# A change to a kernel

A Trainium2 kernel in raw Bass. Each change is traced through the code before it is run; then its result is given, and at the end why.

## The inputs

From the reference program:

~~~python
D_MODEL = 1024
BATCH = 1
SEQ = 1024
DEPTH = 1
A_HEADS = 4
A_QK_DIM = 64
A_WIDTH = A_HEADS * 2 * A_QK_DIM
Q_BLOCK = 128
N_BUCKETS = 32
MAX_DISTANCE = 128
B_HEADS = 4
B_HEAD_DIM = 64
B_WIDTH = B_HEADS * B_HEAD_DIM
B_DECAY_LORA = 64
B_AAA_LORA = 64
B_GATE_LORA = 128
B_LNX_EPS = 64e-5
C_GROUPS = 4
C_GROUP_DIM = 64
C_WIDTH = C_GROUPS * C_GROUP_DIM
CHUNK = 128
A_COLS = 3 * A_WIDTH
B_COLS = 3 * B_WIDTH + B_DECAY_LORA + B_AAA_LORA + B_GATE_LORA
C_COLS = 2 * C_WIDTH
IN_COLS = A_COLS + B_COLS + C_COLS
MIX_WIDTH = A_WIDTH + B_WIDTH + C_WIDTH
N_EXPERTS = 64
TOP_K = 8
N_GROUPS = 8
TOPK_GROUPS = 4
EXPERTS_PER_GROUP = N_EXPERTS // N_GROUPS
D_EXPERT = 256
D_SHARED = 256
ROUTED_SCALE = 2.5
EXPERT_BLOCK = 256
RMS_EPS = 1e-6
kernel_name = 'hybrid_diffattn_rwkv7_gmlp_moe_block'
~~~

The reference program's inputs, by name, type and shape:

~~~text
x: float32 [1, 1024, 1024]
c: float32 [1, 1024]
w_ada: float32 [1, 1024, 6144]
b_ada: float32 [1, 6144]
norm_pre_mix: float32 [1, 1024]
norm_post_mix: float32 [1, 1024]
norm_pre_ffn: float32 [1, 1024]
norm_post_ffn: float32 [1, 1024]
w_in: float32 [1, 1024, 3072]
w_out: float32 [1, 1024, 1024]
rel_bias_table: float32 [32, 4]
diff_lambda: float32 [1, 4, 64]
diff_subln: float32 [1, 128]
rwkv_mu: float32 [1, 1024]
rwkv_w0: float32 [1, 256]
rwkv_w2: float32 [1, 64, 256]
rwkv_a0: float32 [1, 256]
rwkv_a2: float32 [1, 64, 256]
rwkv_g2: float32 [1, 128, 256]
rwkv_k_k: float32 [1, 256]
rwkv_k_a: float32 [1, 256]
rwkv_r_k: float32 [1, 4, 64]
rwkv_lnx_g: float32 [1, 256]
rwkv_lnx_b: float32 [1, 256]
gmlp_ln_g: float32 [1, 256]
gmlp_ln_b: float32 [1, 256]
gmlp_w_s: float32 [1, 4, 128, 128]
gmlp_b_s: float32 [1, 4, 128]
router_w: float32 [1, 1024, 64]
router_bias: float32 [1, 64]
exp_w1: float32 [1, 64, 1024, 256]
exp_w3: float32 [1, 64, 1024, 256]
exp_w2: float32 [1, 64, 256, 1024]
shared_w1: float32 [1, 1024, 256]
shared_w3: float32 [1, 1024, 256]
shared_w2: float32 [1, 256, 1024]
~~~

## The kernel

This version passes the check below. Parts that the changes do not touch are left out, as marked.

~~~python
import concourse.bass as bass
from concourse import mybir
from contextlib import ExitStack
import math
import numpy as np
F32 = mybir.dt.float32
F32R = mybir.dt.float32r
ALU = mybir.AluOpType
ACT = mybir.ActivationFunctionType
AX = mybir.AxisListType
P = 128
D = 1024
S = 1024
NT = S // P
KC = D // P
BANK = 512
AH, AQK = 4, 64
AW = AH * 2 * AQK
BH, BD = 4, 64
BW = BH * BD
CG, CD = 4, 64
CW = CG * CD
A_COLS, B_COLS = 3 * AW, 3 * BW + 64 + 64 + 128
RMS_EPS = 1e-6
LN_EPS = 1e-5
# ... lines 26 to 33 left out
        self.eng, self.sem, self.n = eng, sem, 0
    def then(self, ins):
        self.n += 1
        ins.then_inc(self.sem, 1)
        self.eng.wait_ge(self.sem, self.n)
# ... lines 39 to 42 left out
def project(nc, io, dr, keep):
# ... lines 44 to 46 left out
    RING = 6
    HALF = 2 * D
    GELU_AT = lambda t: 5 + 4 * t
    ADA_AT = [u for u in range(5, 6 * UNITS) if u % 5 in (0, 2, 4)][:2 * KC]
    with ExitStack() as ctx:
        sb = lambda n, s, dt=F32: ctx.enter_context(nc.sbuf_tensor(n, s, dt))
        spent = keep["spent"]
        def sem(n):
            spent.append(ctx.enter_context(nc.semaphore(n)))
            return spent[-1]
        hT = [sb(f"hT_{n}", [P, KC, S], F32R) for n in ("high", "low")]
        hT_at = (nc.sbuf_base + 31) // 32 * 32 - 2 * KC * S * 4
        w_at = hT_at + 2 * KC * S * 4
# ... lines 60 to 62 left out
        acc = [sb(f"ada_sum{j}", [P, HALF]) for j in range(2)]
        ln_g, ln_b, b_s = sb("ln_g", [P, CW]), sb("ln_b", [P, CW]), sb("b_s", [P, CG])
        w_s, w_sT = sb("w_s", [P, CG, P]), sb("w_sT", [P, CG, P])
        zt, yc = sb("zt", [P, 2 * CW]), sb("yc", [P, CW])
        pb_tile = [sb(f"pb_tile{j}", [P, BANK]) for j in range(2)]
        stack, cols = sb("stack", [88, P]), sb("stack_T", [P, 88])
        e_col, cond, one = sb("e_col", [P, KC]), sb("cond", [P, KC]), sb("one_col", [P, 1])
        scale, shift = sb("scale_col", [P, KC]), sb("shift_col", [P, KC])
        mod, modT = sb("mod_col", [P, 4 * KC]), sb("mod_rows", [4 * KC, P])
        xs, st = sb("x_stats", [P, 3, NT]), sb("z_stats", [P, 5])
        bank = [ctx.enter_context(nc.psum_tensor(f"pbank{n}", [P, BANK], F32)) for n in range(8)]
        ps_s, ps_m = bank[6], bank[7]
# ... lines 75 to 82 stand in the diff
        flat_at = BIAS_AT + AH * 2 * P * 4
        table_b = nc.alloc_sbuf_tensor_at("table_b", [N_BUCKETS + 1, AH, P], F32, offset=BIAS_AT)
        oh = nc.alloc_sbuf_tensor_at("onehot", [N_BUCKETS + 1, 3 * P], F32, offset=flat_at)
        table = nc.alloc_sbuf_tensor_at("table", [N_BUCKETS + 1, AH], F32, offset=flat_at + 3 * P * 4)
        full = [acc[0][:, n * BANK:(n + 1) * BANK] for n in range(KC // 2)]
        h_bank = lambda b, k: bank[4 + k % 4] if b else bank[k]
        bias_rows = acc[0][:, 0:AH * 3 * P].rearrange("p (h n) -> p h n", h=AH)
        v_tile = keep["v"]
        mix_mu = v_tile[:, 0:2, :].rearrange("p t n -> p (t n)")
# ... lines 92 to 104 stand in the diff
        wsT_mm, wsT_done = sem("wsT_mm"), sem("wsT_done")
        arg_ready, e_ready, var_in, v_rstd, v_ready, sv_mm, yc_ready, yc_out = (sem(n) for n in (
            "arg_ready", "e_ready", "var_in", "v_rstd", "v_ready", "sv_mm", "yc_ready", "yc_out"))
        act_step, dve_step = sem("act_step"), sem("dve_step")
# ... lines 109 to 112 left out
        w_view = io["w_in"][0].rearrange("(k p) n -> p k n", p=P)
        pieces = [slice(2 * i, 2 * i + 2) for i in range(4)]
        block = ctx.enter_context(nc.Block())
# ... lines 116 to 126 stand in the diff
            def load_group(g):
                for i, k in enumerate(pieces):
# ... lines 129 to 136 stand in the diff
            load_group(1)
            def store_own(i):
                t = i % UNITS
# ... lines 140 to 144 left out
            sp.wait_ge(x_mm, 2 * KC)
            sp.dma_start(mix_mu, io["rwkv_mu"][0:1, :].partition_broadcast(P)).then_inc(mu_in, 16)
            for u in range(6 * UNITS):
                if u % UNITS == 1 and UNITS <= u < 5 * UNITS:
                    sp.wait_ge(proj_mm, u - 1)
                    load_group(u // UNITS + 1)
                if PB0 * UNITS < u <= (PB1 + 1) * UNITS:
                    store_own(u - 1 - PB0 * UNITS)
# ... lines 153 to 159 stand in the diff
            sp.dma_start(dr["rows"][0, HALF:].rearrange("(n p) -> n p", p=P), modT[:]).then_inc(rows_out, 16)
            sp.wait_ge(bias_rows_ready, AH)
            sp.dma_start(dr["bias_by_dist"].rearrange("h p n -> p h n"), bias_rows).then_inc(bias_rows_out, 16)
            sp.wait_ge(bias_rows_out, 16)
            by_dist = dr["bias_by_dist"]
            for h in range(AH):
                src = bass.AP(by_dist.tensor, h * P * 3 * P + P - 1, [[3 * P - 1, P], [1, 2 * P]])
                sp.dma_start(keep["bias"][:, h, :], src).then_inc(bias_in, 16)
# ... lines 168 to 171 left out
            sp.wait_ge(rows_out, 16)
        @block.gpsimd
# ... lines 174 to 180 stand in the diff
                t = i % UNITS
                after = i if t == UNITS - 1 else i + 1
                for k in (i, after):
                    pool.wait_ge(own_out[k % 3], 16 * (k // 3 + 1))
                pool.wait_ge(pb_read, i + 1)
                n = P - 1 if t == UNITS - 1 else P
                pool.dma_start(dr["mixed"][t * P + 1:t * P + 1 + n, mixed_cols(i)], pb_prev[i % 5][0:n, :], accum_op=ALU.add).then_inc(prev_out[i % 5], 16)
            pool.wait_ge(x_mm, KC)
            load_ada(0)
            load_ada(1)
            for u in range(6 * UNITS):
                if 0 <= u - 10 < 2 * UNITS:
                    add_prev(u - 10)
                if u in ADA_AT[:-2]:
                    load_ada(ADA_AT.index(u) + 2)
            for j in range(5):
                pool.wait_ge(prev_out[j], 16 * len(range(j, 2 * UNITS, 5)))
        @block.scalar
        def _(act):
            load_exp_and_ln(nc, act)
            step = Steps(act, act_step)
            act.wait_ge(c_low, 1)
            act.activation(e_col[:], e_col[:], ACT.Exp, scale=-1.0).then_inc(c_exp, 1)
# ... lines 204 to 228 stand in the diff
                    return
                act.wait_ge(proj_mm, u + 1)
                src = bank[u % RING]
                if g == Z:
                    act.copy(z[:, n, :], src[:]).then_inc(proj_read, 1)
                elif g == V:
# ... lines 235 to 238 left out
                    elif n >= 3:
                        act.wait_ge(prev_out[n - 3], 16 * len(range(n - 3, 2 * UNITS, 5)))
# ... lines 241 to 247 stand in the diff
                    if g == Q:
                        act.mul(dst, src[:], AQK ** -0.5).then_inc(proj_read, 1)
                    else:
                        act.copy(dst, src[:]).then_inc(proj_read, 1)
            for u in range(6 * UNITS):
                g, n = u // UNITS, u % UNITS
                if n % 2 == 1 and g < 5:
                    if g >= 1 and n == 1:
                        act.wait_ge(proj_mm, g * UNITS)
                    split(g + 1, n // 2)
                evacuate(u)
                t, at = divmod(u - GELU_AT(0), 4)
                if 0 <= t < NT and at == 0:
                    act.wait_ge(arg_ready, t + 1)
                    act.activation(zt[:], zt[:], ACT.Exp, scale=-1.0).then_inc(e_ready, 1)
                if 0 <= t < NT and at == 1:
                    act.wait_ge(var_in, t + 1)
                    step.then(act.activation(zt[:, 0:CW], z[:, t, CW:2 * CW], ACT.Square, accum_out=st[:, 2:3]))
                    step.then(act.activation(st[:, 3:4], st[:, 2:3], ACT.Ln, scale=1.0 / CW, bias=eps[:, 1:2]))
                    act.activation(st[:, 4:5], st[:, 3:4], ACT.Exp, scale=-0.5).then_inc(v_rstd, 1)
        @block.vector
# ... lines 269 to 274 stand in the diff
            c = cols[:, 80:88]
            dve.tensor_scalar(e_col[:], c, -80.0, None, ALU.max).then_inc(c_low, 1)
            dve.wait_ge(c_exp, 1)
            step.then(ts(e_col[:], e_col[:], 1.0, None, ALU.add))
            step.then(dve.reciprocal(e_col[:], e_col[:]))
            step.then(tt(cond[:], c, e_col[:], ALU.mult))
            def ada_add(part, k, src):
                a = acc[part % 2][:]
                if k == 0:
                    q = ts(a, src, cond[:, 0:1], None, ALU.mult)
# ... lines 285 to 307 stand in the diff
                for k in range(KC):
                    s = slice(b * BANK, (b + 1) * BANK)
                    dve.wait_ge(hT_high, b * KC + k + 1)
# ... lines 311 to 313 left out
                    else:
                        step.then(ts(zt[:], h_bank(b, k)[:], scale[:, k:k + 1], shift[:, k:k + 1], ALU.mult, ALU.add))
# ... lines 316 to 323 stand in the diff
                dve.wait_ge(proj_read, t + 1)
                step.then(tt(zt[:], z[:, t, :], z[:, t, :], ALU.mult))
                step.then(ts(zt[:], zt[:], GELU_3, GELU_1, ALU.mult, ALU.add))
                step.then(tt(zt[:], zt[:], z[:, t, :], ALU.mult))
                ts(zt[:], zt[:], -80.0, None, ALU.max).then_inc(arg_ready, 1)
            def gelu(t):
                v = z[:, t, CW:2 * CW]
                dve.wait_ge(e_ready, t + 1)
                step.then(ts(zt[:], zt[:], 1.0, None, ALU.add))
# ... lines 333 to 336 left out
                ts(v, v, st[:, 1:2], None, ALU.add).then_inc(var_in, 1)
# ... lines 338 to 350 left out
            def mix(u):
                i = u - PB0 * UNITS
                own, prev, src = pb_own[i % 3], pb_prev[i % 5], bank[u % RING][:]
# ... lines 354 to 360 left out
                tt(prev, src, mix_mu[:, mixed_cols(i)], ALU.mult).then_inc(pb_step, 1)
                dve.wait_ge(pb_step, i + 1)
                tt(own, src, prev, ALU.subtract).then_inc(pb_read, 1)
            for u in range(6 * UNITS):
# ... lines 365 to 367 left out
                if n % 2 == 1 and g < 5:
                    low(g + 1, n // 2)
                t, at = divmod(u - GELU_AT(0), 4)
# ... lines 371 to 377 stand in the diff
                if 0 <= t < NT and at == 1:
                    gelu(t)
                if 0 <= t < NT and at == 2:
                    normed(t)
                if u in ADA_AT:
# ... lines 383 to 389 stand in the diff
            dve.tensor_copy(table_b[:], table[:].unsqueeze(2).to_broadcast([N_BUCKETS + 1, AH, P])).then_inc(table_done, 1)
            def bias_of(h):
                dve.wait_ge(bias_mm, h + 1)
# ... lines 393 to 399 stand in the diff
            step.then(stt(m(2), m(2), 1.0, cols[:, 64:72], ALU.add, ALU.mult))
            tt(m(3), m(3), cols[:, 72:80], ALU.mult).then_inc(mod_ready, 1)
            for h in range(AH - 1):
                bias_of(h)
            dve.wait_ge(mod_T, 1)
            dve.tensor_copy(modT[:], ps_m[0:4 * KC, P:2 * P]).then_inc(rows_ready, 1)
            bias_of(AH - 1)
# ... lines 407 to 432 stand in the diff
                w = (w_high[g % 2], w_low[g % 2])
                if u in (1, 3):
                    for k in range(2 * u - 2, 2 * u + 2):
                        transpose_x(1, k)
                if u == 4:
                    pe.wait_ge(hT_low, 2 * KC)
# ... lines 439 to 446 left out
                for k in range(KC):
                    if u == 0:
                        pe.wait_ge(hT_low, k + 1)
                        if k % 2 == 0:
                            pe.wait_ge(low_done, k // 2 + 1)
                    for i, (a, b) in enumerate(PASSES):
                        if g < Q:
                            lhs, rhs = hT[a][:, k, n * P:(n + 1) * P], w[b][:, k, :]
                        else:
                            lhs, rhs = w[b][:, k, (n // 2) * P:(n // 2 + 1) * P], hT[a][:, k, (n % 2) * BANK:(n % 2 + 1) * BANK]
# ... lines 457 to 463 stand in the diff
                t, at = divmod(u + 1 - GELU_AT(0), 4)
                if 1 <= t <= NT and at == 0:
# ... lines 466 to 470 left out
                    for c in range(CG):
                        q = mm(ps_s[:, c * CD:(c + 1) * CD], w_sT[:, c, :], z[:, t - 1, CW + c * CD:CW + (c + 1) * CD], start=True, stop=True)
                    q.then_inc(sv_mm, 1)
                if u == 3 * UNITS - 1:
                    column_sums(1, ps_m, 0)
                if u == 5 * UNITS - 1:
                    column_sums(2, ps_m, 2 * KC)
                if u == 5 * UNITS + 3:
                    pe.wait_ge(mod_ready, 2)
                    pe.transpose(ps_m[0:4 * KC, P:2 * P], mod[:], ident[:]).then_inc(mod_T, 1)
                if 5 * UNITS <= u < 5 * UNITS + AH:
# ... lines 482 to 487 left out
                    mm(ps_s[:, 0:3 * P], table_b[:, h, :], oh[:], start=True, stop=True).then_inc(bias_mm, 1)
# ... lines 489 to 491 left out
def attend(nc, io, dr, keep):
    with ExitStack() as ctx:
# ... lines 494 to 496 left out
        def sem(n):
            spent.append(ctx.enter_context(nc.semaphore(n)))
            return spent[-1]
        ident, qT, kT, v, bias = keep["ident"], keep["qT"], keep["kT"], keep["v"], keep["bias"]
# ... lines 501 to 508 left out
        ps_long = ctx.enter_context(nc.psum_tensor("ps_long", [P, 2, S], F32))
        ps_short = ctx.enter_context(nc.psum_tensor("ps_short", [P, 2, S // 2], F32))
        ps_s = (ps_long, ps_short)
        ps_t, ps_o = (ctx.enter_context(nc.psum_tensor(n, [P, BANK], F32)) for n in ("ps_attnT", "ps_o"))
        consts_in, lam_dot, lam_exp, dve_step, act_step = (sem(n) for n in (
# ... lines 514 to 523 left out
        block = ctx.enter_context(nc.Block())
        @block.gpsimd
        def _(pool):
            for s in cleared:
                pool.sem_clear(s)
        @block.sync
        def _(sp):
            sp.dma_start(lp[:], io["diff_lambda"].rearrange("l a b -> l (a b)").partition_broadcast(P)).then_inc(consts_in, 16)
            sp.dma_start(gain[:], io["diff_subln"][0:1, :].partition_broadcast(P)).then_inc(consts_in, 16)
            rwkv_constants(nc, io, dr, keep, sp)
            for c in range(NT):
                sp.dma_start(mixed[c][:], dr["mixed"][c * P:(c + 1) * P, :]).then_inc(mixed_in, 16)
            for i, (h, n) in enumerate(ITEMS):
                sp.wait_ge(o_ready, i + 1)
                sp.dma_start(dr["ymix"][n * P:(n + 1) * P, h * P:(h + 1) * P], o[i % 2][:]).then_inc(o_out[i % 2], 16)
            for b in range(2):
                sp.wait_ge(o_out[b], 16 * (N // 2))
            sp.wait_ge(mixed_in, 16 * NT)
        @block.scalar
        def _(act):
# ... lines 544 to 560 left out
            def stats(i):
# ... lines 562 to 566 left out
                act.activation(s[:, 10:11], s[:, 9:10], ACT.Exp, scale=-0.5).then_inc(o_rstd, 1)
# ... lines 568 to 580 left out
        def _(dve):
            step = Steps(dve, dve_step)
            tt, ts, stt = dve.tensor_tensor, dve.tensor_scalar, dve.scalar_tensor_tensor
            dve.memset(keep["rwkv"]["wa2"][64:128, BW:], 0.0)
            dve.memset(keep["rwkv"]["wa2"][0:64, 0:BW], 0.0)
            def row_max(i):
# ... lines 587 to 594 left out
                dve.tensor_reduce(st[i % 4][:, 0:2], ps_s[i % 2][:, :, 0:L], AX.X, ALU.max, negate=True).then_inc(s_max, 1)
            def lambdas():
                dve.wait_ge(consts_in, 32)
# ... lines 598 to 605 left out
            def combine(i):
# ... lines 607 to 612 left out
                stt(a[:, 0:L], p[i % 2][1][:, 0:L], s[:, 4:5], p[i % 2][0][:, 0:L], ALU.mult, ALU.add).then_inc(a_ready, 1)
# ... lines 614 to 628 left out
        def _(pe):
# ... lines 630 to 667 left out
SUB = P // 2
# ... lines 669 to 685 left out
    for dst, src in ((k["wa0"][:, 0:BW], pr("rwkv_w0")), (k["wa0"][:, BW:], pr("rwkv_a0")),
                     (k["k_k"][:], pr("rwkv_k_k")), (k["k_a"][:], pr("rwkv_k_a")),
                     (k["r_k"][:], io["rwkv_r_k"].rearrange("l a b -> l (a b)").partition_broadcast(P)),
                     (k["lnx_g"][:], pr("rwkv_lnx_g")), (k["lnx_b"][:], pr("rwkv_lnx_b")),
                     (k["wa2"][64:128, 0:BW], io["rwkv_w2"][0]), (k["wa2"][0:64, BW:], io["rwkv_a2"][0]), (k["g2"][:], io["rwkv_g2"][0]),
                     (k["mask4"][:], io["c_mask4"]), (k["masks"][:], io["c_masks"]), (k["cum_m"][:], io["c_cum"]),
                     (k["halves_m"][:], io["c_halves"])):
        sp.dma_start(dst, src).then_inc(keep["rwkv_in"], 16)
def rwkv(nc, io, dr, keep):
    HALF = math.exp(-0.5)
    with ExitStack() as ctx:
# ... lines 697 to 699 left out
        def sem(n):
            spent.append(ctx.enter_context(nc.semaphore(n)))
            return spent[-1]
        bank = [ctx.enter_context(nc.psum_tensor(f"bank{n}", [P, BANK], F32)) for n in range(8)]
        ident = keep["ident"]
# ... lines 705 to 718 left out
        St, one = sb("state_sum", [P, 2, BD]), sb("one", [P, 1])
        y_out = [sem(f"y_out{j}") for j in range(2)]
        dve_step, act_step, pool_step, w_out_in, ready = (sem(n) for n in ("rwkv_dve_step", "rwkv_act_step", "rwkv_pool_step", "w_out_in", "rwkv_ready"))
# ... lines 722 to 735 left out
        half = lambda h: slice(64 * (h % 2), 64 * (h % 2) + 64)
# ... lines 737 to 753 left out
        block = ctx.enter_context(nc.Block())
        @block.sync
        def _(sp):
            sp.wait_ge(keep["rwkv_in"], 16 * 14)
            sp.sem_inc(ready, 1)
            def store(c):
                sp.wait_ge(y_ready, c + 1)
                sp.dma_start(dr["ymix"][c * P:(c + 1) * P, AW:AW + BW], chunk[c % 2].yo[:]).then_inc(y_out[c % 2], 16)
            sp.dma_start(keep["w_out"][:], io["w_out"][0].rearrange("(k p) n -> p k n", p=P)).then_inc(w_out_in, 16)
            for c in range(NT - 2):
                store(c)
            for t in range(2):
                sp.wait_ge(y_out[t], 16)
                sp.dma_start(keep["ymix_first"][t][:], dr["ymix"][t * P:(t + 1) * P, :]).then_inc(keep["ym_in"][t], 16)
            for c in range(NT - 2, NT):
                store(c)
            sp.wait_ge(w_out_in, 16)
            for j in range(2):
                sp.wait_ge(y_out[j], 16 * NT // 2)
        @block.gpsimd
        def _(pool):
# ... lines 775 to 805 left out
        def _(act):
# ... lines 807 to 812 left out
            def copy_pow(c, k, e):
                dst = (pow2, pow4, pow8, None, pow2, pow4)[k]
# ... lines 815 to 945 left out
        def _(dve):
            step = Steps(dve, dve_step)
            tt, ts, stt = dve.tensor_tensor, dve.tensor_scalar, dve.scalar_tensor_tensor
# ... lines 949 to 956 left out
            def add(c, k, e):
                w = chunk[c % 2]
                dst, src = (w.inv[:, heads(e), :], sums(e)) if k < 4 else (rhs_half(w, e), rhs_sums(e))
# ... lines 960 to 1025 left out
            def off_diagonal(c):
# ... lines 1027 to 1029 left out
                for e in range(2):
                    src = pair(bank[4 + e][:, 0:2 * SUB]).unsqueeze(1).to_broadcast([P, 2, 2, SUB])
# ... lines 1032 to 1122 left out
        def _(pe):
            mm = pe.matmul
# ... lines 1125 to 1232 left out
            def transpose_ops(c):
                w, ops = chunk[c % 2], operands_of[c % 3]
                pe.wait_ge(operands, c + 1)
                for a in range(2):
                    for x in range(2):
                        o = slice((2 * a + x) * P, (2 * a + x + 1) * P)
                        src = w.rhs[:, 0, a * P:(a + 1) * P] if x == 0 else ops[:, 0, a * P:(a + 1) * P]
# ... lines 1240 to 1242 left out
            def grams(c):
                w = chunk[c % 2]
                pe.wait_ge(opsT_ready, c + 1)
                for a in range(2):
                    for x in range(2):
                        at = (2 * a + x) * P
# ... lines 1249 to 1364 left out
def norm_route(nc, io, dr, keep):
    with ExitStack() as ctx:
        sb = lambda n, s, dt=F32: ctx.enter_context(nc.sbuf_tensor(n, s, dt))
        sem = lambda n: ctx.enter_context(nc.semaphore(n))
        cleared = keep["spent"]
        bank = [ctx.enter_context(nc.psum_tensor(f"rbank{n}", [P, BANK], F32)) for n in range(8)]
        ident, upper, w_out, seen, tab, lists = (keep[n] for n in ("ident", "upper", "w_out", "seen", "tab", "list_ids"))
# ... lines 1372 to 1374 left out
        post, scale, shift = sb("post_scale", [P, D]), sb("scale2", [P, D]), sb("shift2", [P, D])
        e_bias = sb("router_bias", [P, E])
        ones, strict, before = sb("ones", [P, P]), sb("strict", [P, P]), sb("group_before", [P, NG, NG])
# ... lines 1378 to 1388 left out
        consts_in, weights_in, zero_done, zero_out, dve_step, act_step = (sem(n) for n in (
# ... lines 1390 to 1405 left out
        block = ctx.enter_context(nc.Block())
        @block.sync
        def _(sp):
# ... lines 1409 to 1453 left out
        def _(pool):
            flat = dr["lists"].rearrange("r (n a) -> (r n) a", a=1)
            for s in cleared:
                pool.sem_clear(s)
            pool.wait_ge(lists_in, 16)
            pool.wait_ge(consts_in, 16 * 14)
            for t in range(NT):
                w = lane[t % 2]
                pool.wait_ge(pos_done, t + 1)
                pool.dma_start(dr["h2"][rows(t), D:], w.wt[:]).then_inc(W_out[t % 2], 16)
                for n in range(TOP_K):
                    pool.indirect_dma_start(flat, bass.IndirectOffsetOnAxis(ap=w.dest[:, n:n + 1], axis=0), ids[:, t:t + 1], None).then_inc(lists_out[t % 2], 16)
            pool.wait_ge(row_ready, 1)
            for j in range(2):
                pool.wait_ge(lists_out[j], nth(NT) * TOP_K)
            pool.indirect_dma_start(list_rows[:], None, dr["lists"], bass.IndirectOffsetOnAxis(ap=row[:], axis=0)).then_inc(rows_in, 16)
            pool.wait_ge(proj_mm, NT)
            for j in range(2):
                pool.wait_ge(W_out[j], nth(NT))
                pool.wait_ge(h2_out[j], nth(NT))
            for n in range(3):
                pool.wait_ge(idx_ready, n + 1)
                pool.indirect_dma_start(keep["xg"][n][:], None, dr["h2"], bass.IndirectOffsetOnAxis(ap=idx[n][:], axis=0),
                                         bounds_check=S - 1, oob_is_err=False).then_inc(keep["xg_in"][n], 16)
        @block.scalar
        def _(act):
            load_exp_and_ln(nc, act)
            step = Steps(act, act_step)
            eps = keep["eps"][:, 0:1]
# ... lines 1483 to 1547 left out
        def _(dve):
            step = Steps(dve, dve_step)
            tt, ts, stt = dve.tensor_tensor, dve.tensor_scalar, dve.scalar_tensor_tensor
# ... lines 1551 to 1694 left out
        def _(pe):
            mm = pe.matmul
# ... lines 1697 to 1810 left out
def experts(nc, io, dr, keep):
    I32 = mybir.dt.int32
    DE = D + E
    with ExitStack() as ctx:
        sb = lambda n, s, dt=F32: ctx.enter_context(nc.sbuf_tensor(n, s, dt))
        sem = lambda n: ctx.enter_context(nc.semaphore(n))
        pt = lambda n: ctx.enter_context(nc.psum_tensor(n, [P, BANK], F32))
        ident, tab, lists = keep["ident"], keep["tab"], keep["list_ids"]
# ... lines 1819 to 1841 left out
        w13_ready, w2_ready, dve_step = sem("w13_ready"), sem("w2_ready"), sem("e_dve_step")
# ... lines 1843 to 1845 left out
        x_mm, x_copied, xw_ready, up_mm, silu_done, act_ready, at_mm, aT_ready, dn_mm, y_ready, y_out, y_free = (
            sem(n) for n in ("x_mm", "x_copied", "xw_ready", "up_mm", "silu_done", "act_ready",
                             "at_mm", "aT_ready", "dn_mm", "y_ready", "e_y_out", "e_y_free"))
        TURNS = (BLOCKS + 3) // 4
        block = ctx.enter_context(nc.Block())
# ... lines 1851 to 1855 left out
        def _(sp):
            def load(e, s, turn, after):
                if after is not None:
                    sp.wait_ge(w_low, sp.value_load(tab[0:1, 3, bass.ds(after, 1)], min_val=4, max_val=4 * BLOCKS))
                if after is not None or s >= PREFETCHED:
                    load_up(sp, io, keep, e, s)
                if after is not None or s:
                    before = (s - 1) % SLOTS
                    sp.wait_ge(w2_in[before], turn * 32 + (32 if s else 0))
                    sp.sem_inc(w2_ready, 1)
                if after is not None:
                    sp.wait_ge(dn_mm, sp.value_load(tab[0:1, 2, bass.ds(after, 1)], min_val=1, max_val=BLOCKS) + 1)
                if after is not None or s >= PREFETCHED:
                    load_down(sp, io, keep, e, s)
                sp.wait_ge(w13_in[s], turn * 128 + 128)
                sp.sem_inc(w13_ready, 1)
            for s in range(SLOTS):
                load(s, s, 0, None)
            with sp.Fori(1, E // SLOTS) as i:
                for s in range(SLOTS):
                    load(i * SLOTS + s, s, i, i * SLOTS + s - SLOTS)
            sp.wait_ge(w2_in[SLOTS - 1], E // SLOTS * 32)
            sp.sem_inc(w2_ready, 1)
            for half in range(2):
                sp.wait_ge(w_low, sp.value_load(tab[0:1, 3, E - SLOTS + 1 + half:E - SLOTS + 2 + half], min_val=4, max_val=4 * BLOCKS))
                for t in range(4 * half, 4 * half + 4):
                    sp.dma_start(keep["x2"][half][:, t % 4, :], dr["x2"][t * P:(t + 1) * P, :]).then_inc(keep["x2_in"][half], 16)
            sp.wait_ge(dn_mm, sp.value_load(tab[0:1, 2, E - SLOTS + 1:E - SLOTS + 2], min_val=1, max_val=BLOCKS) + 1)
            sp.dma_start(keep["post2"][:], dr["rows"][:, 5 * D:6 * D].partition_broadcast(P)).then_inc(keep["post_in"], 16)
        @block.gpsimd
        def _(pool):
            nb = n_blocks(pool)
            pool.sem_inc(y_free, 3)
            def gather(n, j):
                pool.wait_ge(idx_ready, n + 1)
                pool.sem_inc(held, 1)
                pool.indirect_dma_start(xg[j][:], None, dr["h2"], bass.IndirectOffsetOnAxis(ap=idx[j][:], axis=0),
                                         bounds_check=S - 1, oob_is_err=False).then_inc(xg_in[j], 16)
            for j in range(2):
                pool.wait_ge(acc_out[j], 8 * NT)
            with pool.Fori(0, TURNS) as i:
                with pool.If(nb > i * 4):
                    for j in range(4):
                        b = i * 4 + j
                        pool.wait_ge(x_mm, b + 1)
                        pool.wait_ge(xw_ready, b + 1)
                        gather(b + 3, (j + 3) % 4)
                        pool.wait_ge(y_ready, b + 2)
                        pool.wait_ge(idx_ready, b + 5)
                        pool.sem_inc(held, 1)
                        pool.wait_ge(y_out, b * 16)
                        pool.sem_inc(y_free, 1)
                        pool.indirect_dma_start(dr["acc"], bass.IndirectOffsetOnAxis(ap=sidx[j][:], axis=0), y[j % 2][:], None,
                                                bounds_check=S - 1, oob_is_err=False, compute_op=ALU.add).then_inc(y_out, 16)
            pool.wait_ge(y_out, (nb + 3) // 4 * 64)
        @block.scalar
        def _(act):
# ... lines 1913 to 1918 left out
            def split(n, par, pieces):
                e, w = entry(act, 0, n, E - 1), entry(act, 1, n, SLOTS - 1)
                act.wait_ge(w13_ready, e + 1)
                for which, k in pieces:
                    act.copy(w13_s[par][0][:, which, k], w13[:, bass.ds(w, 1), which, k].squeeze(1)).then_inc(w_high, 1)
# ... lines 1924 to 1956 left out
        def _(dve):
# ... lines 1958 to 2008 left out
        def _(pe):
            nb = n_blocks(pe)
            pe.sem_inc(dn_mm, 1)
            def x_transpose(n, j, turn):
# ... lines 2013 to 2015 left out
                q.then_inc(x_mm, 1)
# ... lines 2017 to 2055 left out
def load_down(eng, io, keep, e, s):
    w2 = keep["w_experts"][:, s, 2 * KC * F:].rearrange("p (k d) -> p k d", k=FC)
    view = io["exp_w2"][0].rearrange("e (p k) d -> e p k d", p=P)[bass.ds(e, 1)].squeeze(0)
    for half in range(FC):
        eng.dma_start(w2[:, half], view[:, half, :]).then_inc(keep["w2_in"][s], 16)
def finish(nc, io, dr, keep, out):
    with ExitStack() as ctx:
        sb = lambda n, s: ctx.enter_context(nc.sbuf_tensor(n, s, F32))
        sem = lambda n: ctx.enter_context(nc.semaphore(n))
# ... lines 2065 to 2071 left out
        block = ctx.enter_context(nc.Block())
        @block.sync
        def _(sp):
            for t in range(NT):
                sp.dma_start(a[t][:], dr["acc"][t * P:(t + 1) * P, :]).then_inc(acc_in[t], 16)
            for t in range(NT):
                sp.wait_ge(sums, t + 1)
                sp.dma_start(out[0][t * P:(t + 1) * P, :], x2[t]).then_inc(outs, 16)
            sp.wait_ge(outs, 16 * NT)
        @block.scalar
        def _(act):
            load_exp_and_ln(nc, act)
            step = Steps(act, act_step)
            for t in range(NT):
                act.wait_ge(acc_in[t], 16)
                step.then(act.activation(junk[t % 2][:], a[t][:], ACT.Square, accum_out=st[:, t, 0:1]))
                step.then(act.activation(st[:, t, 1:2], st[:, t, 0:1], ACT.Ln, scale=1.0 / D, bias=keep["eps"][:, 0:1]))
                act.activation(st[:, t, 2:3], st[:, t, 1:2], ACT.Exp, scale=-0.5).then_inc(rstd, 1)
        @block.vector
        def _(dve):
            dve.wait_ge(keep["post_in"], 16)
            def times_post(t):
                dve.wait_ge(acc_in[t], 16)
                dve.tensor_tensor(ap[t][:], a[t][:], post[:], ALU.mult).then_inc(posted, 1)
            times_post(0)
            for t in range(NT):
                if t + 1 < NT:
                    times_post(t + 1)
                dve.wait_ge(keep["x2_in"][t // 4], 64)
                dve.wait_ge(posted, t + 1)
                dve.wait_ge(rstd, t + 1)
                dve.scalar_tensor_tensor(x2[t], ap[t][:], st[:, t, 2:3], x2[t], ALU.mult, ALU.add).then_inc(sums, 1)
# ... lines 2104 to 2108 left out
def constants():
# ... lines 2110 to 2114 left out
    lower, upper = s > t, s < t
    half = s // SUB == t // SUB
    sub = lambda x: x[:, 0:SUB] | x[:, SUB:P]
    block = s // 16 == t // 16
# ... lines 2119 to 2138 left out
        "c_halves": f(-math.exp(-0.5) * np.concatenate([s < SUB, s >= SUB], 1)),
    }
def build(nc, io, out, dr):
# ... lines 2142 to 2161 stand in the diff
            keep["bias"] = nc.alloc_sbuf_tensor_at("bias", [P, AH, 2 * P], F32, offset=BIAS_AT)
            project(nc, io, dr, keep)
            keep["rwkv_in"] = ctx.enter_context(nc.semaphore("rwkv_in"))
            at, keep["rwkv"] = RWKV_AT, {}
            for n, s in (("wa0", [P, 2 * BW]), ("k_k", [P, BW]), ("k_a", [P, BW]), ("r_k", [P, BW]), ("lnx_g", [P, BW]),
                         ("lnx_b", [P, BW]), ("wa2", [P, 2 * BW]), ("g2", [P, BW]), ("mask4", [P, 4, SUB]), ("masks", [P, 4, SUB]), ("cum_m", [P, P]),
                         ("halves_m", [P, 2])):
                keep["rwkv"][n] = nc.alloc_sbuf_tensor_at(n, s, F32, offset=at)
                at += 4 * math.prod(s[1:])
            keep["mixed"] = [nc.alloc_sbuf_tensor_at(f"p_mixed{j}", [P, B_COLS], F32, offset=MIXED_AT + j * B_COLS * 4) for j in range(NT)]
# ... lines 2172 to 2174 left out
        keep["tab"] = ctx.enter_context(nc.sbuf_tensor("tab", [1, 4, NB], mybir.dt.int32))
        keep["ym_in"] = [ctx.enter_context(nc.semaphore(f"ymix_in{j}")) for j in range(2)]
        keep["ymix_first"] = [nc.alloc_sbuf_tensor_at(f"ymix_first{j}", [P, D], F32, offset=YMIX_AT + j * D * 4) for j in range(2)]
        keep["idx_ready"] = ctx.enter_context(nc.semaphore("idx_ready"))
        keep["idx"] = [ctx.enter_context(nc.sbuf_tensor(f"idx{j}", [P, 1], mybir.dt.int32)) for j in range(4)]
        keep["xg_in"], keep["acc_out"] = ([ctx.enter_context(nc.semaphore(f"{n}{j}")) for j in range(m)] for n, m in (("xg_in", 4), ("acc_out", 2)))
        keep["xg"] = [nc.alloc_sbuf_tensor_at(f"gathered{j}", [P, D + E], F32, offset=XG_AT + j * (D + E) * 4) for j in range(4)]
        for n in ("w13_in", "w2_in"):
            keep[n] = [ctx.enter_context(nc.semaphore(f"{n}{s}")) for s in range(SLOTS)]
        keep["w_out"] = nc.alloc_sbuf_tensor_at("w_out", [P, KC, D], F32, offset=W_OUT_AT)
        rwkv(nc, io, dr, keep)
        keep["post_in"], keep["x2_in"] = ctx.enter_context(nc.semaphore("post_in")), [ctx.enter_context(nc.semaphore(f"x2_kept_in{n}")) for n in range(2)]
# ... lines 2187 to 2200 left out
def kernel(**inputs):
# ... lines 2202 to 2204 left out
    arrays, io = {}, {}
    for name, a in [(n, np.ascontiguousarray(inputs[n])) for n in _INS] + list(constants().items()):
        arrays[f"in_{name}"] = a
        io[name] = nc.dram_tensor(f"in_{name}", a.shape, mybir.dt.from_np(a.dtype), kind="ExternalInput").ap()
    out = nc.dram_tensor("out_x", (1, S, D), F32, kind="ExternalOutput").ap()
    dr = {
        "rows": nc.dram_tensor("rows", (1, 6 * D), F32).ap(),
        "mixed": nc.dram_tensor("mixed", (S, B_COLS), F32).ap(),
        "bias_by_dist": nc.dram_tensor("bias_by_dist", (AH, P, 3 * P), F32).ap(),
        "x2": nc.dram_tensor("x2", (S, D), F32).ap(),
        "h2": nc.dram_tensor("h2", (S + P, D + E), F32).ap(),
        "lists": nc.dram_tensor("lists", (E * LISTS + 1, P), F32).ap(),
        "acc": nc.dram_tensor("acc", (S + P, D), F32).ap(),
        "ymix": nc.dram_tensor("ymix", (S, D), F32).ap(),
# ... lines 2219 to 2222 left out
~~~

## The check

Each version is built for the chip and then run in the instruction-level simulator with its race detector on. The run must end, and the outputs must be finite and agree with the reference within bounds. A version can fail by a data race, a semaphore race, a deadlock, NaN or inf, wrong values, a read of memory that it has not written, or a refusal by the build. The simulator fills memory that was never written with NaN and refuses most reads of bytes that still belong to an earlier tile. The race detector takes semaphore waits and drains, with what follows from them, as order. Queue order serves between TensorE's matmuls and transposes, except in the row-tile case below; on another engine it does not order a compute instruction's write after an earlier compute instruction's read, whatever the distance. It also counts as data races, when nothing orders them, two engines on one PSUM bank and 32-partition quadrant, reads included; two matmuls from different row tiles of one tiling mode into one bank and quadrant; and two Pool instructions in which different Q7 cores both read or both write the same 16 partitions, the cores being counted from each operand's start partition. A wait on an engine's compute instruction covers its earlier compute instructions. Most reads of SBUF or PSUM bytes last written under another tensor's name are refused, padding included.

## Change 1, to the kernel above

~~~diff
--- before.py
+++ after.py
@@ -75,8 +75,8 @@
         flat = lambda x: x[:].rearrange("p a b -> p (a b)")
         quarter = lambda x, j: flat(x)[:, j * D:(j + 1) * D]
         x = [quarter(keep["qT"], t) for t in range(4)] + [quarter(keep["v"], t) for t in range(4)]
-        ada_first = [nc.alloc_sbuf_tensor_at(f"w_ada{n}", [P, HALF], F32, offset=at + n % 4 * HALF * 4)[:]
-                     for n, at in enumerate([w_at + 2 * KC * BANK * 4] * 4 + [hT_at] * 4)]
+        ada_first = [nc.alloc_sbuf_tensor_at(f"w_ada{n}", [P, HALF], F32, offset=hT_at + n * HALF * 4) for n in range(KC)]
+        SCALE, SHIFT = slice(D, HALF), slice(0, D)
         ada_slot = [flat(keep["qT"])[:, j * HALF:(j + 1) * HALF] for j in range(2)]
         z = keep["kT"][:].rearrange("p a b -> p (a b)").rearrange("p (t n) -> p t n", t=NT)
         ident, upper, eps = keep["ident"], keep["upper"], keep["eps"]
@@ -92,13 +92,13 @@
         pb_own, pb_prev = [pb_tile[0][:], pb_tile[1][:], v_tile[:, 2, :]], [v_tile[:, 3 + j, :] for j in range(5)]
         mixed_cols = lambda i: slice(i // UNITS * BANK, (i // UNITS + 1) * BANK)
         stack_in, consts_in = sem("stack_in"), sem("consts_in")
-        ada_in = [sem(f"ada_in{n}") for n in range(KC)]
+        ada_in = [[sem(f"ada_{half}_in{k}") for k in range(KC)] for half in ("scale", "shift")]
         slot_in = [nc.alloc_semaphore(name=f"ada_slot_in{n}") for n in range(2)]
         x_in = [sem(f"x_in{n}") for n in range(NT)]
         w_in = [[sem(f"w_in{j}_{i}") for i in range(4)] for j in range(2)]
         stack_T, cols_ready, c_low, c_exp, ones_ready = sem("stack_T"), sem("cols_ready"), sem("c_low"), sem("c_exp"), sem("ones_ready")
-        ada_sum, ada_mm, mod_ready, mod_T, rows_ready, rows_out = sem("ada_summed"), sem("ada_mm"), sem("mod_ready"), sem("mod_T"), sem("rows_ready"), sem("rows_out")
-        x_rstd, xn_ready, x_mm, hT_high, hT_low = sem("x_rstd"), sem("xn_ready"), sem("x_mm"), sem("hT_high_done"), sem("hT_low_done")
+        first_sum, ada_sum, ada_mm, mod_ready, mod_T, rows_ready, rows_out = sem("ada_first_summed"), sem("ada_summed"), sem("ada_mm"), sem("mod_ready"), sem("mod_T"), sem("rows_ready"), sem("rows_out")
+        x_rstd, xn_ready, x_mm, hT_high, hT_low = sem("x_rstd"), [sem(f"xn_ready{b}") for b in range(2)], sem("x_mm"), sem("hT_high_done"), sem("hT_low_done")
         high_done, low_done = sem("w_high_done"), sem("w_low_done")
         proj_mm, proj_read = sem("proj_mm"), sem("proj_read")
         pb_step, pb_read, own_out, prev_out = sem("pb_step"), sem("pb_read"), [sem(f"pb_own_out{j}") for j in range(3)], [nc.alloc_semaphore(name=f"pb_prev_out{j}") for j in range(5)]
@@ -116,11 +116,10 @@
         @block.sync
         def _(sp):
             rows = lambda name: io[name][0].rearrange("(n p) -> n p", p=P)
+            sp.dma_start(ident[:], io["c_ident"]).then_inc(stack_in, 16)
             for at, name, n in ((0, "b_ada", 48), (48, "norm_pre_mix", 8), (56, "norm_post_mix", 8), (64, "norm_pre_ffn", 8),
                                 (72, "norm_post_ffn", 8), (80, "c", 8)):
                 sp.dma_start(stack[at:at + n, :], rows(name)).then_inc(stack_in, 16)
-            for k in range(KC):
-                sp.dma_start(ada_first[k], io["w_ada"][0][k * P:(k + 1) * P, 0:HALF]).then_inc(ada_in[k], 16)
             def load_x(tiles):
                 for t in tiles:
                     sp.dma_start(x[t], io["x"][0][t * P:(t + 1) * P, :]).then_inc(x_in[t], 16)
@@ -129,8 +128,11 @@
                     sp.dma_start(w_raw[g % 2][:, k, :], w_view[:, k, COLS[g]:COLS[g] + BANK]).then_inc(w_in[g % 2][i], 16)
             load_x(range(4))
             load_group(0)
+            for n, part in enumerate((SCALE, SHIFT)):
+                for k in range(KC):
+                    sp.dma_start(ada_first[k][:, part], io["w_ada"][0][k * P:(k + 1) * P, part]).then_inc(ada_in[n][k], 16)
             load_x(range(4, NT))
-            for dst, src in ((w_s[:], io["gmlp_w_s"][0].rearrange("g t s -> t g s")), (ln_g[:], io["gmlp_ln_g"][0:1, :].partition_broadcast(P)),
+            for dst, src in ((upper[:], io["c_upper"]), (w_s[:], io["gmlp_w_s"][0].rearrange("g t s -> t g s")), (ln_g[:], io["gmlp_ln_g"][0:1, :].partition_broadcast(P)),
                              (ln_b[:], io["gmlp_ln_b"][0:1, :].partition_broadcast(P))):
                 sp.dma_start(dst, src).then_inc(consts_in, 16)
             sp.dma_start(b_s[:], io["gmlp_b_s"][0].rearrange("g t -> t g"), allow_slow_non_contiguous=True).then_inc(consts_in, 16)
@@ -153,7 +155,7 @@
                 if u >= GELU_AT(0) + 5 and (u - GELU_AT(0) - 5) % 4 == 0 and (u - GELU_AT(0) - 5) // 4 < NT:
                     store_yc((u - GELU_AT(0) - 5) // 4)
                 if u == 4 * UNITS:
-                    sp.wait_ge(ada_mm, 2)
+                    sp.wait_ge(ada_mm, 3)
                     sp.dma_start(table[0:N_BUCKETS, :], io["rel_bias_table"]).then_inc(table_in, 16)
                     sp.dma_start(oh[:], io["c_onehot"]).then_inc(table_in, 16)
             sp.wait_ge(rows_ready, 1)
@@ -174,7 +176,7 @@
         def _(pool):
             def load_ada(n):
                 if n >= 2:
-                    pool.wait_ge(ada_sum, KC + n - 1)
+                    pool.wait_ge(ada_sum, n - 1)
                 r = n % KC
                 pool.dma_start(ada_slot[n % 2], io["w_ada"][0][r * P:(r + 1) * P, HALF * (1 + n // KC):HALF * (2 + n // KC)]).then_inc(slot_in[n % 2], 16)
             def add_prev(i):
@@ -204,25 +206,31 @@
             def split(g, i):
                 act.wait_ge(w_in[g % 2][i], g // 2 * 16 + 16)
                 act.copy(w_high[g % 2][:, pieces[i], :], w_raw[g % 2][:, pieces[i], :]).then_inc(high_done, 1)
-            for b in range(2):
+            def x_stats(b):
                 for t in range(4 * b, 4 * b + 4):
                     act.wait_ge(x_in[t], 16)
                     step.then(act.activation(acc[1][:, 0:D], x[t], ACT.Square, accum_out=xs[:, 0, t:t + 1]))
                 s = slice(4 * b, 4 * b + 4)
                 step.then(act.activation(xs[:, 1, s], xs[:, 0, s], ACT.Ln, scale=1.0 / D, bias=eps[:, 0:1]))
                 act.activation(xs[:, 2, s], xs[:, 1, s], ACT.Exp, scale=-0.5).then_inc(x_rstd, 1)
+            x_stats(0)
+            act.wait_ge(x_rstd, 1)
+            for t in range(4):
+                act.activation(x[t], x[t], ACT.Identity, scale=xs[:, 2, t:t + 1]).then_inc(xn_ready[0], 1)
+            for i in range(4):
+                split(0, i)
+            act.wait_ge(mod_ready, 1)
+            for b in range(2):
+                if b:
+                    x_stats(b)
                 for k in range(KC):
                     act.wait_ge(x_mm, b * KC + k + 1)
-                    if b == 0 and k == 0:
-                        act.wait_ge(mod_ready, 1)
                     at, col, add = h_bank(b, k), scale[:, k:k + 1], shift[:, k:k + 1]
                     act.activation(hT[0][:, k, b * BANK:(b + 1) * BANK], at[:], ACT.Identity, scale=col, bias=add).then_inc(hT_high, 1)
                     if k % 2:
                         if b:
                             act.wait_ge(hT_low, k + 1)
                         act.activation(full[k // 2], at[:], ACT.Identity, scale=col, bias=add).then_inc(full_ready, 1)
-                        if b == 0:
-                            split(0, k // 2)
             def evacuate(u):
                 g, n = u // UNITS, u % UNITS
                 if g in (PB0, PB1):
@@ -241,7 +249,7 @@
                     act.copy(keep["v"][:, n, :], src[:]).then_inc(proj_read, 1)
                 else:
                     if g == Q and n == 0:
-                        act.wait_ge(ada_sum, 3 * KC)
+                        act.wait_ge(ada_sum, 2 * KC)
                     if g == K and n == 0:
                         act.wait_ge(yc_ready, NT)
                     dst = (keep["qT"], keep["kT"])[g - Q][:, n // 2, (n % 2) * BANK:(n % 2 + 1) * BANK]
@@ -269,6 +277,9 @@
         def _(dve):
             step = Steps(dve, dve_step)
             tt, ts, stt = dve.tensor_tensor, dve.tensor_scalar, dve.scalar_tensor_tensor
+            dve.memset(eps[:, 0:1], RMS_EPS)
+            dve.memset(eps[:, 1:2], LN_EPS)
+            dve.memset(eps[:, 2:3], 64e-5)
             dve.memset(one[:], 1.0).then_inc(ones_ready, 1)
             dve.wait_ge(stack_T, 1)
             step.then(dve.tensor_copy(cols[:], ps_m[:, 0:88]))
@@ -285,23 +296,34 @@
                 else:
                     q = stt(a, src, cond[:, k:k + 1], a, ALU.mult, ALU.add)
                 q.then_inc(ada_sum, 1)
-                dve.wait_ge(ada_sum, part * KC + k + 1)
+                dve.wait_ge(ada_sum, (part - 1) * KC + k + 1)
+            def ada_first_add(n, cs, k):
+                a, src = acc[0][:, cs], ada_first[k][:, cs]
+                dve.wait_ge(ada_in[n][k], 16)
+                if k == 0:
+                    q = ts(a, src, cond[:, 0:1], None, ALU.mult)
+                else:
+                    q = stt(a, src, cond[:, k:k + 1], a, ALU.mult, ALU.add)
+                q.then_inc(first_sum, 1)
+                dve.wait_ge(first_sum, n * KC + k + 1)
             def normalize_x(b):
                 dve.wait_ge(x_rstd, b + 1)
                 for t in range(4 * b, 4 * b + 4):
-                    ts(x[t], x[t], xs[:, 2, t:t + 1], None, ALU.mult).then_inc(xn_ready, 1)
-            for k in range(KC):
-                dve.wait_ge(ada_in[k], 16)
-                ada_add(0, k, ada_first[k])
-            normalize_x(0)
-            dve.wait_ge(ada_mm, 1)
-            step.then(tt(shift[:], ps_m[:, 0:KC], cols[:, 0:KC], ALU.add))
-            step.then(tt(scale[:], ps_m[:, KC:2 * KC], cols[:, KC:2 * KC], ALU.add))
-            stt(scale[:], scale[:], 1.0, cols[:, 48:56], ALU.add, ALU.mult).then_inc(mod_ready, 1)
-            dve.wait_ge(mod_ready, 1)
+                    ts(x[t], x[t], xs[:, 2, t:t + 1], None, ALU.mult).then_inc(xn_ready[b], 1)
+            for n, part in enumerate((SCALE, SHIFT)):
+                for k in range(KC):
+                    ada_first_add(n, part, k)
             def low(g, i):
                 dve.wait_ge(high_done, g * 4 + i + 1)
                 tt(w_low[g % 2][:, pieces[i], :], w_raw[g % 2][:, pieces[i], :], w_high[g % 2][:, pieces[i], :], ALU.subtract).then_inc(low_done, 1)
+            dve.wait_ge(ada_mm, 1)
+            step.then(tt(scale[:], ps_m[:, KC:2 * KC], cols[:, KC:2 * KC], ALU.add))
+            step.then(stt(scale[:], scale[:], 1.0, cols[:, 48:56], ALU.add, ALU.mult))
+            low(0, 0)
+            low(0, 1)
+            dve.wait_ge(ada_mm, 2)
+            tt(shift[:], ps_m[:, 0:KC], cols[:, 0:KC], ALU.add).then_inc(mod_ready, 1)
+            dve.wait_ge(mod_ready, 1)
             for b in range(2):
                 if b:
                     normalize_x(b)
@@ -316,8 +338,8 @@
                         whole = zt[:]
                     tt(hT[1][:, k, s], whole, hT[0][:, k, s], ALU.subtract).then_inc(hT_low, 1)
                     dve.wait_ge(hT_low, b * KC + k + 1)
-                    if b == 0 and k % 2:
-                        low(0, k // 2)
+                    if b == 0 and k in (1, 3):
+                        low(0, 2 + k // 2)
             dve.wait_ge(wsT_mm, 1)
             tt(w_sT[:], ps_m[:].rearrange("p (g n) -> p g n", g=CG), upper[:].unsqueeze(1).to_broadcast([P, CG, P]), ALU.mult).then_inc(wsT_done, 1)
             def gelu_arg(t):
@@ -371,7 +393,7 @@
                 if at == 0:
                     if 0 <= t < NT:
                         if t == 0:
-                            dve.wait_ge(consts_in, 64)
+                            dve.wait_ge(consts_in, 80)
                         gelu_arg(t)
                     if 0 <= t - 1 < NT:
                         gate(t - 1)
@@ -383,7 +405,7 @@
                     n = ADA_AT.index(u)
                     dve.wait_ge(slot_in[n % 2], n // 2 * 16 + 16)
                     ada_add(1 + n // KC, n % KC, ada_slot[n % 2])
-            dve.wait_ge(ada_mm, 2)
+            dve.wait_ge(ada_mm, 3)
             dve.memset(table[N_BUCKETS:N_BUCKETS + 1, :], NEG).then_inc(table_done, 1)
             dve.wait_ge(table_in, 32)
             dve.wait_ge(table_done, 1)
@@ -393,7 +415,7 @@
                 step.then(dve.tensor_copy(st[:, 0:1], ps_s[:, 0:1]))
                 ts(bias_rows[:, h, :], ps_s[:, 0:3 * P], st[:, 0:1], None, ALU.subtract).then_inc(bias_rows_ready, 1)
                 dve.wait_ge(bias_rows_ready, h + 1)
-            dve.wait_ge(ada_mm, 3)
+            dve.wait_ge(ada_mm, 4)
             step.then(tt(mod[:], ps_m[:, 0:4 * KC], cols[:, 2 * KC:6 * KC], ALU.add))
             m = lambda s: mod[:, s * KC:(s + 1) * KC]
             step.then(tt(m(0), m(0), cols[:, 56:64], ALU.mult))
@@ -407,26 +429,32 @@
         @block.tensor
         def _(pe):
             mm = pe.matmul
-            pe.wait_ge(stack_in, 16 * 6)
+            pe.wait_ge(stack_in, 16 * 7)
             pe.transpose(ps_m[:, 0:88], stack[:], ident[0:88, 0:88]).then_inc(stack_T, 1)
             pe.wait_ge(ones_ready, 1)
+            def first_column_sums(n, part):
+                pe.wait_ge(first_sum, (n + 1) * KC)
+                for at in range(part.start // P, part.stop // P):
+                    q = mm(ps_m[:, at:at + 1], acc[0][:, at * P:(at + 1) * P], one[:], start=True, stop=True)
+                q.then_inc(ada_mm, 1)
             def column_sums(part, ps, at):
-                pe.wait_ge(ada_sum, (part + 1) * KC)
+                pe.wait_ge(ada_sum, part * KC)
                 for n in range(2 * KC):
                     q = mm(ps[:, at + n:at + n + 1], acc[part % 2][:, n * P:(n + 1) * P], one[:], start=True, stop=True)
                 q.then_inc(ada_mm, 1)
-            column_sums(0, ps_m, 0)
             def transpose_x(b, k):
-                pe.wait_ge(xn_ready, 4 * b + 4)
-                if b == 0 and k == KC - 1:
-                    pe.wait_ge(mod_ready, 1)
+                pe.wait_ge(xn_ready[b], 4)
                 if b:
                     pe.wait_ge(hT_low, KC if k < 4 else KC + k - 3)
                 for t in range(4):
                     q = pe.transpose(h_bank(b, k)[:, t * P:(t + 1) * P], x[4 * b + t][:, k * P:(k + 1) * P], ident[:])
                 q.then_inc(x_mm, 1)
-            for k in range(KC):
+            for k in range(KC - 1):
                 transpose_x(0, k)
+            for n, part in enumerate((SCALE, SHIFT)):
+                first_column_sums(n, part)
+            pe.wait_ge(mod_ready, 1)
+            transpose_x(0, KC - 1)
             PASSES = ((0, 0), (0, 1), (1, 0))
             for u in range(6 * UNITS):
                 g, n = u // UNITS, u % UNITS
@@ -457,7 +485,7 @@
                         q = mm(bank[u % RING][:], lhs, rhs, start=(k == 0 and i == 0), stop=(k == KC - 1 and i == 2))
                 q.then_inc(proj_mm, 1)
                 if u == 4:
-                    pe.wait_ge(consts_in, 64)
+                    pe.wait_ge(consts_in, 80)
                     for c in range(CG):
                         q = pe.transpose(ps_m[:, c * P:(c + 1) * P], w_s[:, c, :], ident[:])
                     q.then_inc(wsT_mm, 1)
@@ -2142,20 +2170,6 @@
     with ExitStack() as ctx:
         sb = lambda n, s: ctx.enter_context(nc.sbuf_tensor(n, s, F32))
         keep = {"spent": [], "ident": sb("ident", [P, P]), "upper": sb("upper", [P, P]), "eps": sb("eps", [P, 4])}
-        consts_in = ctx.enter_context(nc.semaphore("masks_in"))
-        eps_done = ctx.enter_context(nc.semaphore("eps_done"))
-        with nc.Block() as block:
-            @block.sync
-            def _(sp):
-                sp.dma_start(keep["ident"][:], io["c_ident"]).then_inc(consts_in, 16)
-                sp.dma_start(keep["upper"][:], io["c_upper"]).then_inc(consts_in, 16)
-                sp.wait_ge(consts_in, 32)
-            @block.vector
-            def _(dve):
-                dve.memset(keep["eps"][:, 0:1], RMS_EPS)
-                dve.memset(keep["eps"][:, 1:2], LN_EPS)
-                dve.memset(keep["eps"][:, 2:3], 64e-5).then_inc(eps_done, 1)
-                dve.wait_ge(eps_done, 1)
         with ExitStack() as qkv:
             for n, s in (("qT", [P, AH, S]), ("kT", [P, AH, S]), ("v", [P, NT, AW])):
                 keep[n] = qkv.enter_context(nc.sbuf_tensor(n, s, F32))
~~~

### Trace

**Step 1. Inventory, in the diff's order.**
- `ada_first`: eight [P, HALF] tensors, now all at `hT_at + n * HALF * 4`. `SCALE` is columns 1024..2047 and `SHIFT` is 0..1023.
- Semaphores: `ada_in` becomes 2×8, `first_sum` is new, and `xn_ready` becomes two.
- SP: `ident` loads on `stack_in`. The w_ada loads split into halves and move after `load_group(0)`. `upper` loads on `consts_in`.
- SP `ada_mm` wait goes 2→3. Pool `load_ada` wait goes `KC + n - 1` → `n - 1`.
- Scalar: `x_stats(b)` becomes a function. The engine normalizes x[0..3] itself, does all four `split(0, i)`, then waits `mod_ready`.
- Scalar: the Q wait goes `3 * KC` → `2 * KC`.
- Vector: eps memsets, `ada_first_add`, and a new order of scale, `low(0,0)`, `low(0,1)`, shift.
- Vector: `low(0,2)` and `low(0,3)` fall at k = 1, 3. `consts_in` goes to 80, and `ada_mm` to 3 and 4.
- Tensor: `stack_in` 112, `first_column_sums` on `ps_m`, transposes 0..6 first, and transpose 7 after `mod_ready`.
- build: the block that loaded ident, upper and eps goes.

**Step 2. Placement of `ada_first`.** HALF*4 = 8192 bytes, and eight of them make 65536. `hT_at` is the base less 2*8*1024*4 = 65536, so the tensors cover both hT halves exactly and end at `w_at`. Could a write to hT land before an `ada_first` read? `hT[0]` is written by Scalar after `act.wait_ge(mod_ready, 1)`. `mod_ready` comes from a Vector instruction behind all sixteen `ada_first_add` calls. `hT[1]` is written by Vector after `hT_high`. Both are covered. The elements are handles now, but every use indexes them, as in `ada_first[k][:, part]`.

**Step 3. The removed block.** Who now orders ident, upper and eps?
- `ident`: seven DMAs on `stack_in` make 112, and Tensor waits `16 * 7` before its first transpose.
- `eps`: Scalar's first use is in `x_stats(0)`, behind `act.wait_ge(c_low, 1)`. The `c_low` increment stands on a Vector compute instruction later than the memsets, and a wait on an engine's compute instruction covers its earlier compute instructions.
- `upper`: `consts_in` now counts upper, w_s, ln_g, ln_b and b_s, which is 80. Tensor waits 80 before `wsT_mm`, and Vector reads `upper` after `wsT_mm`. Vector also waits 80 before `gelu_arg(0)`.

All three uses have an ordering line.

**Step 4. Counts.** `ada_mm` rises once each for scale, shift, part 1 and part 2. The waits at 3 on SP and Vector therefore mean part 1, and 4 means part 2. `ada_sum` now starts at part 1, so `(part - 1) * KC + k + 1` runs 1..16. `load_ada(2)` waits 1, the first read of slot 0. Q waits 16, and `column_sums(1)` waits 8. `first_sum` runs 1..16 through `n * KC + k + 1`, all by Vector. These agree.

**Step 5. Does the start deadlock?** Scalar does `x_stats(0)`, raises `xn_ready[0]` to 4, splits four pieces after `w_in[0][i]`, then waits `mod_ready`. Tensor does transposes k = 0..6 into banks 0..6, then waits `first_sum` 8 and 16. Vector does sixteen adds, waits `ada_mm` 1, forms scale, and runs `low(0,0)` and `low(0,1)` on `high_done` 1 and 2, which Scalar raised without needing `mod_ready`. It then waits `ada_mm` 2. At u = 0 Tensor needs `low_done` up to 4. Vector reaches that at k = 3 of b = 0 with `high_done` 4. No cycle appears.

**Step 6. `acc[0]` while Tensor sums it.** For n = 0 Tensor reads columns 1024..2047 after `first_sum` ≥ 8. Vector may be writing columns 0..1023 for SHIFT at that time. The bytes are disjoint and in SBUF. Scalar's `full` writes to `acc[0]` come after `mod_ready`, which follows `ada_mm` 2 and so both sums.

**Step 7. Bank 7 under the two column sums.** `ps_m` is `bank[7]`. For n = 0 the loop takes `at` = 8..15 and writes `ps_m[:, 8:16]`, and the last matmul raises `ada_mm` to 1. For n = 1 `at` = 0..7 and it writes `ps_m[:, 0:8]`, in the same 2 KiB bank and on all four quadrants.

Vector's side is `dve.wait_ge(ada_mm, 1)` followed by `tt(scale[:], ps_m[:, KC:2 * KC], ...)`, a read of that bank. What holds Tensor's second group until this read ends? Its only wait is `pe.wait_ge(first_sum, (n + 1) * KC)`, which is 16 for n = 1. Vector issues all sixteen adds before waiting on `ada_mm`, so `first_sum` reaches 16 ahead of the read and says nothing about its completion.

What holds Vector's read until the second group ends? It waits only for 1. The wait for `ada_mm` 2 comes later, after the scale steps and the two `low` calls. So Tensor's writes to `ps_m[:, 0:8]` and Vector's read of `ps_m[:, 8:16]` are unordered in both directions.

The columns differ, but the Trainium skill's page "PSUM — Partial Sum Buffer" says a different address in the same bank and quadrant still collides, and tells authors to guard by bank × quadrant. The check counts this pair as a data race. The old code had a single group and a single wait, so no column sum wrote bank 7 during its reads.

**Step 8. Remaining places.** `transpose_x(0, 7)` also writes bank 7, but `pe.wait_ge(mod_ready, 1)` puts it after the shift read. The copy of `cols` out of `ps_m` finishes under `step.then` before any `first_sum`, so it is clear of the first group. Scalar's in-place scaling of x[0..3] follows its own `x_rstd` wait, and Tensor waits `xn_ready[0]` 4. `normalize_x(1)` uses `xn_ready[1]`, and Tensor waits 4 there. Ten more semaphores are made and two go; the total stands in left-out lines and cannot be formed.

**Step 9. Weighing.** Placement, constants, counts and the start-up order hold. One fault stands: bank 7 is written by Tensor for the shift sums with no order against Vector's read of the scale sums. It needs no rare schedule, because the ordering edge is missing and both sides become free at `ada_mm` = 1. No earlier build refusal or hang was found. The forecast is a data race, of the PSUM bank kind, early in `project`.

Verdict before the run: it fails with a data race (chance of passing: 4 in 100).

### Result

The version failed with a data race.

~~~text
PsumBankConflict: PSUM bank conflict (core 0): DVE READ(pbank7) and the earlier PE WRITE(pbank7) both use PSUM bank 7, partitions 0-31, and nothing orders them: the earlier instruction is PE instruction #45 and engine DVE is only synchronized with PE instructions through #37.
Prior Instruction I-1243 :  PE Matmult out=[dt.float32@pbank7_set+7:[[512, 128], [1, 1]]] in=[dt.float32@one_col_set:[[1, 128], [1, 1]], dt.float32@ada_sum0_set+896:[[2048, 128], [1, 128]]] start_tensor_calc=True stop_tensor_calc=True tile_size=(128, 128) tile_position=(0, 0)  update:S[ada_mm]++1
Current Instruction I-640 : DVE TensorTensor wait:S[ada_mm]>=1 out=[dt.float32@scale_col_set:[[8, 128], [1, 8]]] in=[dt.float32@pbank7_set+8:[[512, 128], [1, 8]], dt.float32@stack_T_set+8:[[88, 128], [1, 8]]] op=AluOpType.add  update:S[dve_step]++1
~~~

## Trying a fix

Step 7 found this. PE #45 is the shift group's last matmul, writing pbank7 column 7; I-640 reads columns 8 to 15 after `ada_mm` 1, which covers PE only through #37. Vector must wait for 2 before the scale read; banks 0 to 6 hold transposes.

~~~diff
--- before.py
+++ after.py
@@ -317,10 +317,9 @@
                 dve.wait_ge(high_done, g * 4 + i + 1)
                 tt(w_low[g % 2][:, pieces[i], :], w_raw[g % 2][:, pieces[i], :], w_high[g % 2][:, pieces[i], :], ALU.subtract).then_inc(low_done, 1)
-            dve.wait_ge(ada_mm, 1)
+            dve.wait_ge(ada_mm, 2)
             step.then(tt(scale[:], ps_m[:, KC:2 * KC], cols[:, KC:2 * KC], ALU.add))
             step.then(stt(scale[:], scale[:], 1.0, cols[:, 48:56], ALU.add, ALU.mult))
             low(0, 0)
             low(0, 1)
-            dve.wait_ge(ada_mm, 2)
             tt(shift[:], ps_m[:, 0:KC], cols[:, 0:KC], ALU.add).then_inc(mod_ready, 1)
             dve.wait_ge(mod_ready, 1)
~~~

Both reads of `ps_m` now follow the last shift matmul, and transpose 7 stays behind `mod_ready`. No cycle arises: the shift group needs only `first_sum` 16, raised by Vector before this wait. No count, semaphore or address changes. The split loads and the order around `low` remain. What is left is a fault that the early stop hid, perhaps in a left-out line that relied on the removed block or the older order. Chance of passing: 86 in 100.

The patched version passed the check.

The run confirms the cure in the simulator; the patched version was not run on a chip. It gives up the overlap of the scale steps, `low(0, 0)` and `low(0, 1)` with the shift matmuls. "Vector must wait for 2" is too strong: Tensor could wait for the scale read. "No count" is false: the awaited count goes 1→2. "Needs only `first_sum` 16" omits transposes queued ahead, which need `xn_ready[0]`.

## Why change 1 failed

The deciding rule, from the page "PSUM — Partial Sum Buffer" of the Trainium skill, is that two engines on one bank and quadrant need order whatever the address. In the old kernel one group of sixteen matmuls had ended before Vector's single wait could pass, and `transpose_x(0, 7)` waited for `mod_ready`. A chip would be harmed where the accesses overlap: that page reports `PSUM_COLLISION` and wrong read data. Not run on a chip.

The trace in hindsight. The verdict was right, and step 7 decided it.

Step 9 is false in "both sides become free at `ada_mm` = 1". Tensor has no wait on `ada_mm` before its shift group; that group is held by `first_sum` ≥ 16, as step 7 itself says, and by queue order. The verdict does not change.

The recount of step 8 holds: 8 + 1 + 1 = 10 semaphores added, 2 removed. The semaphore total rests on left-out lines. The pass of the patched version bears out, in the simulator, the counts of step 4 and the start-up order of step 5, there with Vector's wait for `ada_mm` 2 moved ahead of the scale read.

To carry over. When one matmul group into a PSUM bank is split in two with an earlier wait for the first part, check that the reader of the first part is ordered against the second group's writes to that bank and quadrant, even at disjoint columns.
